# A change to a kernel

A Trainium2 kernel in Tile. Each change is traced through the code before it is run; then its result is given, and at the end why.

## The inputs

From the reference program:

~~~python
D_MODEL = 1024
BATCH = 1
SEQ = 256
DEPTH = 2
DEEPNORM_ALPHA = (2.0 * DEPTH) ** 0.25
DEEPNORM_BETA = (8.0 * DEPTH) ** -0.25
LN_EPS = 1e-5
N_ATTN_HEADS = 8
REL_BUCKETS = 32
REL_MAX_DIST = 2048
A_HEADS = 8
A_HEAD_DIM = D_MODEL // 16
A_WIDTH = A_HEADS * A_HEAD_DIM
A_PATTERNS = ((128, 1), (512, 4), (2048, 16))
A_BLOCK = 128
B_HEADS = 4
B_HEAD_DIM = D_MODEL // 8
B_WIDTH = B_HEADS * B_HEAD_DIM
B_CHUNK = 128
B_CONV = 4
AB_AQ = 0
AB_AK = AB_AQ + A_WIDTH
AB_AV = AB_AK + A_WIDTH
AB_BQ = AB_AV + A_WIDTH
AB_BK = AB_BQ + B_WIDTH
AB_BV = AB_BK + B_WIDTH
AB_BO = AB_BV + B_WIDTH
AB_BI = AB_BO + B_WIDTH
AB_BF = AB_BI + B_HEADS
AB_PROJ = AB_BF + B_HEADS
AB_MIX = A_WIDTH + B_WIDTH
C_HEADS = 8
C_GROUPS = 2
C_HPG = C_HEADS // C_GROUPS
C_HEAD_DIM = D_MODEL // 8
C_WIDTH = C_HEADS * C_HEAD_DIM
CMP_BLOCK = 32
CMP_STRIDE = 16
CMP_HIDDEN = 256
SLC_BLOCK = 64
SLC_TOP_N = 16
WIN = 512
C_QBLOCK = 64
C_OFF_KV = C_WIDTH
C_PROJ = C_OFF_GATE + 3 * C_HEADS
CHUNK = 64
def setup_inputs(seed=0):
    out = dict(first_inputs(seed))
    for name, value in second_inputs(seed + 1).items():
        if name != "x":
            out[name + "_2"] = value
    return out
def setup_inputs(seed=0):
    import zlib
    import numpy as np
    out = dict(_drawn_inputs(seed))
    spreads = {}
    factors = {'rel_bias': 4.0,
     'ab_head_norm': 6.595,
     'c_gate_b': 8.0,
     'c_cmp_pos': 3.538,
     'moe_br_g': 6.474,
     'moe_br_e': 8.0,
     'b_gate_2': 4.577,
     'gla_norm_g_2': 7.397,
     'sgu_ln_g_2': 7.342,
     'sgu_ln_b_2': 8.0,
     'sgu_b_2': 7.096}
    for name, (base, spread) in spreads.items():
        noise = np.random.default_rng([zlib.crc32(name.encode()), seed]).standard_normal(out[name].shape)
        drawn = base * np.exp(spread * noise) if base else spread * noise
        out[name] = jnp.asarray(drawn.astype(out[name].dtype))
    for name, factor in factors.items():
        out[name] = (out[name] * factor).astype(out[name].dtype)
    return out
~~~

## The kernel

This version passes the check below. Parts that the changes do not touch are left out, as marked.

~~~python
import math
from contextlib import ExitStack
import numpy as np
import concourse.bacc as _bacc
import concourse.bass as bass
import concourse.tile as _tile
from concourse import mybir
from concourse._compat import with_exitstack
from concourse.bass_utils import run_bass_kernel_spmd
F32 = mybir.dt.float32
F32R = mybir.dt.float32r
F16 = mybir.dt.float16
# ... lines 13 to 19 left out
PSUM = bass.MemoryType.PSUM
DRAM = bass.MemoryType.DRAM
P = 128
T = 256
D = 1024
KD = 8
# ... lines 26 to 29 left out
N_POOL = 19
POOL_U = ()
# ... lines 32 to 40 left out
def f32(ap):
    return ap.bitcast(F32)
def load_w(K, src, first=0):
    r = [None, None]
    for h in (first, 1 - first):
        r[h] = K.ring.tile([P, 2048], F32, name="w", tag="w")
        K.nc.sync.dma_start(r[h], src[:, h * 2048:(h + 1) * 2048])
    return r
def load_wk(K, src, first=0):
    return [w.rearrange("p (k c) -> p k c", k=4) for w in load_w(K, src, first)]
def split(K, srcs, shape, eng=None):
    eng = eng or K.nc.vector
    wh = K.spl.tile([P] + list(shape), F32R, name="wh", tag="wh")
    wl = K.spl.tile([P] + list(shape), F32R, name="wl", tag="wl")
    n = shape[0] // len(srcs)
    for i, src in enumerate(srcs):
        s = slice(i * n, (i + 1) * n)
        K.nc.scalar.copy(wh[:, s], src)
        eng.tensor_sub(wl[:, s], src, f32(wh[:, s]))
    return wh, wl
def proj_x(K, xh, xl, w, ncg, evac, engs="v"):
    nc = K.nc
    for cg in range(ncg):
        wh, wl = split(K, [v[:, :, cg * P:(cg + 1) * P] for v in w], [KD, P],
                       nc.gpsimd if engs[cg % len(engs)] == "g" else nc.vector)
        ps = K.ps.tile([P, T], F32, name="px", tag="ps")
        for k in range(KD):
            nc.tensor.matmul(ps, wh[:, k], xh[:, k], start=(k == 0), stop=False)
            nc.tensor.matmul(ps, wh[:, k], xl[:, k], start=False, stop=False)
        for k in range(KD):
            nc.tensor.matmul(ps, wl[:, k], xh[:, k], start=False, stop=(k == KD - 1))
        evac(cg, ps)
def mm_t(K, ps, xh, xl, w, n, order=(0, 2, 4, 6)):
    nc = K.nc
    for k0 in order:
        first, last = k0 == order[0], k0 == order[-1]
        wh, wl = split(K, [w[k0 // 4][:, k0 % 4:k0 % 4 + 2]], [2, n])
        for t in range(2):
            tt = slice(t * P, (t + 1) * P)
            for k in range(k0, k0 + 2):
                nc.tensor.matmul(ps[t], xh[:, k, tt], wh[:, k - k0], start=first and k == k0, stop=False)
                nc.tensor.matmul(ps[t], xl[:, k, tt], wh[:, k - k0], start=False, stop=False)
            for k in range(k0, k0 + 2):
                nc.tensor.matmul(ps[t], xh[:, k, tt], wl[:, k - k0], start=False,
                                 stop=last and k == k0 + 1)
def proj_t(K, xh, xl, w, n, evac):
    ps = [K.ps.tile([P, n], F32, name=f"pt{t}", tag="ps") for t in range(2)]
# ... lines 88 to 94 stand in the diff
    for t in range(2):
        tt = slice(t * P, (t + 1) * P)
        for i in range(len(ws)):
            ps = K.ps.tile([P, n], F32, name=f"pt{t}", tag="ps")
            for k in range(KD):
                wh, wl = (a[:, k % st] for a in sp[i][k // st])
                nc.tensor.matmul(ps, xh[:, k, tt], wh, start=(k == 0), stop=False)
# ... lines 102 to 107 stand in the diff
    for k in range(KD):
        nc.tensor.matmul(ps, wh[:, k], xh[:, k], start=(k == 0), stop=False)
        nc.tensor.matmul(ps, wh[:, k], xl[:, k], start=False, stop=False)
    for k in range(KD):
        nc.tensor.matmul(ps, wl[:, k], xh[:, k], start=False, stop=(k == KD - 1))
def out_proj(K, yh, yl, src, order=(0, 2, 4, 6)):
    nc = K.nc
    ps = []
    for n in range(2):
        w = load_wk(K, src[n], order[0] // 4)
        ps.append([K.ps.tile([P, 512], F32, name=f"po{n}{t}", tag="ps") for t in range(2)])
        if n == 0:
            mm_t(K, ps[n], yh, yl, w, 512, order)
            continue
        sp = [split(K, [w[k0 // 4][:, k0 % 4:k0 % 4 + 2]], [2, 512]) for k0 in order]
        for t in range(2):
            tt = slice(t * P, (t + 1) * P)
            for i, k0 in enumerate(order):
                for k in (k0, k0 + 1):
                    wh, wl = sp[i][0][:, k - k0], sp[i][1][:, k - k0]
                    nc.tensor.matmul(ps[n][t], yh[:, k, tt], wh, start=(k == order[0]), stop=False)
                    nc.tensor.matmul(ps[n][t], yl[:, k, tt], wh, start=False, stop=False)
                    nc.tensor.matmul(ps[n][t], yh[:, k, tt], wl, start=False, stop=(k == order[-1] + 1))
    return ps
def rstd_of(K, var, n, nm):
    r = K.small.tile([P, n], F32, name="rs" + nm, tag="rs" + nm)
    K.nc.vector.tensor_scalar_add(r, var, EPS)
    K.nc.gpsimd.tensor_tensor(r, r, K.mhalf[:, :n], OP.pow)
    return r
def ln_core(K, z, t, width=1024):
    nc = K.nc
    nb = width // 512
    st = K.small.tile([P, nb, 6], F32, name="bst", tag=f"bst{nb}")
    for b in range(nb):
        nc.vector.bn_stats(st[:, b], z[:, b * 512:(b + 1) * 512])
    mv = K.small.tile([P, 2], F32, name="bmv", tag="bmv")
    nc.vector.bn_aggr(mv, st)
    r = rstd_of(K, mv[:, 1:2], 1, "ln")
    nmr = K.small.tile([P, 1], F32, name="nmr", tag="nmr")
    nc.vector.scalar_tensor_tensor(nmr, mv[:, 0:1], -1.0, r, op0=OP.mult, op1=OP.mult)
    return r, nmr
def make_xt(K, h, x32=None):
    nc = K.nc
    xh = K.xt.tile([P, KD, T], F32R, name="xh", tag="xh")
    xl = K.xt.tile([P, KD, T], F32R, name="xl", tag="xl")
    for t in range(2):
        tt = slice(t * P, (t + 1) * P)
        for k in range(0, KD, 4):
            pool = K.pa if (k // 4 + t) % 2 else K.psu
            ps = pool.tile([P, 4, P], F32, name="pxt", tag="pa" if pool is K.pa else "psu")
            for j in range(4):
                nc.tensor.transpose(ps[:, j], h[:, t, (k + j) * P:(k + j + 1) * P], K.ident)
            nc.scalar.copy(xh[:, k:k + 4, tt], ps)
            nc.vector.tensor_sub(xl[:, k:k + 4, tt], ps, f32(xh[:, k:k + 4, tt]))
            if x32 is not None:
                nc.scalar.copy(x32[:, k:k + 4, tt], ps)
# ... lines 164 to 168 left out
def layer_norm(K, z, gi, need_xt=True, x32=None, both=False):
    nc = K.nc
    gb, bb = K.affine(gi)
    halves = [slice(0, 512), slice(512, 1024)]
    for t in range(2):
        if t and both:
            jk = K.spl.tile([P, D], F32, name="jk", tag="wh")
            mv = K.small.tile([P, 2], F32, name="lnm", tag="lnm")
            nc.scalar.activation(jk, z[:, t], AF.Copy, accum_out=mv[:, 0:1])
            nc.vector.tensor_scalar_mul(mv[:, 0:1], mv[:, 0:1], -1.0 / D)
            nc.scalar.activation(jk, z[:, t], AF.Square, bias=mv[:, 0:1], accum_out=mv[:, 1:2])
            r = K.small.tile([P, 2], F32, name="lnr", tag="lnr")
            nc.vector.tensor_scalar(r[:, 0:1], mv[:, 1:2], 1.0 / D, EPS, op0=OP.mult, op1=OP.add)
            nc.gpsimd.tensor_tensor(r[:, 0:1], r[:, 0:1], K.mhalf[:, :1], OP.pow)
            nc.vector.tensor_mul(r[:, 1:2], r[:, 0:1], mv[:, 0:1])
            for i, bs in enumerate(halves):
                nc.scalar.activation(z[:, t, bs], z[:, t, bs], AF.Identity, bias=r[:, 1:2], scale=r[:, 0:1])
                eng = nc.vector if i == 0 else nc.gpsimd
                eng.tensor_mul(z[:, t, bs], z[:, t, bs], gb[:, bs])
                eng.tensor_add(z[:, t, bs], z[:, t, bs], bb[:, bs])
            continue
        st = K.small.tile([P, 2, 6], F32, name="bst", tag="bst2")
        for b, bs in enumerate(halves):
            nc.vector.bn_stats(st[:, b], z[:, t, bs])
        mv = K.small.tile([P, 2], F32, name="bmv", tag="bmv")
        nc.vector.bn_aggr(mv, st)
        r = rstd_of(K, mv[:, 1:2], 1, "ln")
        nc.vector.scalar_tensor_tensor(z[:, t], z[:, t], mv[:, 0:1], gb, op0=OP.subtract, op1=OP.mult)
        for bs in halves:
            K.normed = nc.vector.scalar_tensor_tensor(z[:, t, bs], z[:, t, bs], r, bb[:, bs],
                                                      op0=OP.mult, op1=OP.add)
    return z, make_xt(K, z, x32) if need_xt else None
def mixer_ab(K, xh, xl, load_consts):
    nc = K.nc
    with ExitStack() as c:
        pool = c.enter_context(K.tc.tile_pool(name="mab", bufs=1))
        wk = c.enter_context(K.tc.tile_pool(name="mabw", bufs=2))
        wg = K.ring.tile([P, 2048], F32, name="w", tag="w").rearrange("p (k c) -> p k c", c=64)[:, 0:KD]
        nc.sync.dma_start(wg, K.A["ab_wg"])
# ... lines 208 to 211 left out
        wq = load_wk(K, K.A["ab_w"][3])
# ... lines 213 to 215 left out
        pg = K.ps.tile([64, T], F32, name="pg", tag="ps")
        proj_small(K, xh, xl, wg, 64, pg)
# ... lines 218 to 221 left out
        nc.scalar.activation(gi, pg[0:4], AF.Identity, bias=gbias[0:4])
        nc.scalar.activation(gf, pg[32:36], AF.Identity, bias=gbias[32:36])
# ... lines 224 to 226 left out
        nc.scalar.activation(e, e, AF.Ln, bias=1.0)
# ... lines 228 to 241 left out
        nc.scalar.activation(sc[:, 128:], M[:, 128:], AF.Exp, bias=m1, scale=-1.0)
# ... lines 243 to 245 left out
        for ch in range(2):
            s = slice(ch * P, (ch + 1) * P)
            pc = K.pa.tile([P, 12], F32, name="pc", tag="pa")
            nc.tensor.transpose(pc[:, 0:4], r[:, s], K.ident[0:4, 0:4])
            nc.tensor.transpose(pc[:, 4:8], em[:, s], K.ident[0:4, 0:4])
            if ch == 1:
                nc.tensor.transpose(pc[:, 8:12], sc[:, s], K.ident[0:4, 0:4])
# ... lines 253 to 256 left out
        def conv(c2, w):
            def evac(cg, ps):
# ... lines 259 to 261 left out
                nc.scalar.copy(xp[:, 3:], ps)
# ... lines 263 to 268 left out
            proj_x(K, xh, xl, w, 4, evac)
# ... lines 270 to 273 left out
        w = load_wk(K, K.A["ab_w"][0])
        proj_x(K, xh, xl, w, 4, lambda cg, ps: nc.scalar.mul(qT[:, cg], ps, 0.125))
        conv(1, load_wk(K, K.A["ab_w"][4]))
        nc.sync.dma_start(K.h, K.A["x"])
        bias = K.ring.tile([P, 2048], F32, name="w", tag="w").rearrange("p (h t) -> p h t", t=T)
        nc.sync.dma_start(bias, K.A["biasraw"])
        nc.vector.tensor_add(bias, bias, cab[:, 5 * P:].unsqueeze(1).to_broadcast([P, 8, T]))
        PT = mem[1][:, 0:1024].rearrange("p (c h t) -> p c h t", c=2, h=4)
        wkc = pool.tile([P, 4], F32, name="gwk")
        for h in range(4):
            pm = K.pa.tile([P, T], F32, name="pm", tag="pa")
            nc.tensor.matmul(pm, cab[0:4, (h + 1) * P:(h + 2) * P], M, start=True, stop=True)
            for ch in range(2):
                nc.vector.tensor_sub(PT[:, ch, h], cab[:, 0:P], pm[:, ch * P:(ch + 1) * P])
                nc.scalar.activation(PT[:, ch, h], PT[:, ch, h], AF.Exp, bias=cols[:, ch, h:h + 1])
# ... lines 289 to 293 left out
        w = load_wk(K, K.A["ab_w"][5])
        proj_t(K, xh, xl, w, 512,
               lambda t, ps: nc.scalar.copy(bv[:, t, :, 0:128], ps.rearrange("p (h v) -> p h v", h=4)))
        scale = 128.0 ** -0.5
        ktok = mem[1][:, 1024:1536].rearrange("p (h k) -> p h k", h=4)
        pk = K.pa.tile([P, 4, P], F32, name="pk", tag="pa")
        for h in range(4):
            nc.tensor.transpose(pk[:, h], bqk[:, 4 + h, 0:P], K.ident)
        nc.scalar.copy(ktok, pk)
        Cst = mem[0][:, 1040:1560].rearrange("p (h v) -> p h v", h=4)
        for h in range(4):
            vw = wk.tile([P, 130], F32, name="vw")
            nc.vector.tensor_scalar_mul(vw, bv[:, 0, h], wkc[:, h:h + 1])
            pC = K.pa.tile([P, 130], F32, name="pC", tag="pa")
            nc.tensor.matmul(pC, ktok[:, h], vw, start=True, stop=True)
            nc.scalar.copy(Cst[:, h], pC)
        qs = mem[1][:, 1536:2048].rearrange("p (h t) -> p h t", h=4)
        pq = K.pa.tile([P, 4, P], F32, name="pqs", tag="pa")
# ... lines 312 to 315 left out
        for ch in range(2):
            s = slice(ch * P, (ch + 1) * P)
            pS = K.pa.tile([P, 4, P], F32, name="pS", tag="pa")
# ... lines 319 to 346 left out
        w = load_wk(K, K.A["ab_w"][1])
        proj_x(K, xh, xl, w, 4, lambda cg, ps: nc.scalar.copy(kT[:, cg], ps))
        w = load_wk(K, K.A["ab_w"][2])
        proj_t(K, xh, xl, w, 512, lambda t, ps: nc.scalar.copy(av[:, t], ps))
        yh = K.yt.tile([P, KD, T], F32R, name="yh", tag="yh")
        yl = K.yt.tile([P, KD, T], F32R, name="yl", tag="yl")
        def attention(hpp):
            PTs = []
            for i in range(2):
# ... lines 356 to 358 left out
                for t in range(2):
                    nk = P * (t + 1)
                    tt = slice(t * P, (t + 1) * P)
                    ps = K.psu.tile([P, 2, nk], F32, name="pl", tag="psu")
# ... lines 363 to 366 left out
                    softmax_rows(K, wk, s, ps, bias[:, 4 * hpp + i:4 * hpp + i + 3:2, T - nk:], 2)
                    pt = K.pa.tile([P, 2, t + 1, P], F32, name="ptr", tag="pa")
                    for a in range(2):
                        for kt in range(t + 1):
                            nc.tensor.transpose(pt[:, a, kt], s[:, a, kt * P:(kt + 1) * P], K.ident)
                    nc.scalar.copy(PTa[:, :, 0:t + 1, tt], pt)
            for a in range(2):
                hp = 2 * hpp + a
                po = K.pa.tile([P, T], F32, name="po", tag="pa")
# ... lines 376 to 382 left out
                nc.scalar.copy(yh[:, hp], po)
                nc.vector.tensor_sub(yl[:, hp], po, f32(yh[:, hp]))
        def gated():
# ... lines 386 to 388 left out
            w = load_wk(K, K.A["ab_w"][6])
            proj_t(K, xh, xl, w, 512, lambda t, ps: nc.scalar.activation(bo[:, t], ps, AF.Sigmoid))
            for ch in range(2):
# ... lines 392 to 395 left out
                py = K.ps.tile([P, 4, P], F32, name="py", tag="ps")
                for h in range(4):
                    nc.tensor.transpose(py[:, h], hs[:, ch, h], K.ident)
                nc.scalar.copy(yh[:, 4:8, s], py)
# ... lines 400 to 403 left out
    return yh, yl
def softmax_rows(K, wk, s, ps, bias, n, gate=None):
    nc = K.nc
    nc.vector.tensor_add(s, ps, bias)
    nm = wk.tile([P, n], F32, name="nm", tag=f"nm{n}")
    sm = wk.tile([P, n], F32, name="sm", tag=f"sm{n}")
    nc.vector.tensor_reduce(nm, s, AX.X, OP.max, negate=True)
    for i in range(n):
        nc.scalar.activation(s[:, i], s[:, i], AF.Exp, bias=nm[:, i:i + 1], accum_out=sm[:, i:i + 1])
    nc.vector.reciprocal(sm, sm)
    if gate is not None:
        nc.vector.tensor_mul(sm, sm, gate)
    nc.vector.tensor_scalar_mul(s[:, 0], s[:, 0], sm[:, 0:1])
    for i in range(1, n):
        nc.scalar.mul(s[:, i], s[:, i], sm[:, i:i + 1])
def mixer_c(K, xh, xl):
    nc, A = K.nc, K.A
    with ExitStack() as c:
        pool = c.enter_context(K.tc.tile_pool(name="mc", bufs=1))
        wk = c.enter_context(K.tc.tile_pool(name="mcw", bufs=2))
        mem = [K.yt.tile([P, 2048], F32, name="mem" + n, tag=n) for n in ("yh", "yl")]
        def sm(shape, name, dt=F32):
            return pool.tile([P] + list(shape), dt, name=name)
        bias = sm([8, T], "biasc")
        nc.sync.dma_start(bias, A["biasraw"])
        mc = K.ring.tile([P, 2048], F32, name="w", tag="w")[:, 0:T]
        nc.sync.dma_start(mc, A["c_mc"])
        nc.vector.tensor_add(bias, bias, mc.unsqueeze(1).to_broadcast([P, 8, T]))
        cb = sm([2, 8, 16], "cb")
        nc.sync.dma_start(cb, A["c_cbias"])
        cm = sm([2, 2, 16], "cm")
        nc.sync.dma_start(cm, A["c_cmask"])
        for t in range(2):
            nc.vector.tensor_add(cb[:, t], cb[:, t], cm[:, 0, t].unsqueeze(1).to_broadcast([P, 8, 16]))
        pos = sm([2, 32], "pos")
        nc.sync.dma_start(pos, A["c_pos"])
        w2 = mem[0][:, 1536:2048].rearrange("p (a c n) -> p a c n", a=2, c=2)
        nc.sync.dma_start(w2, A["c_w2"])
        gb = pool.tile([24, 1], F32, name="gbc")
        nc.sync.dma_start(gb, A["c_gb"])
        wg = K.ring.tile([P, 2048], F32, name="w", tag="w")[:, 0:192].rearrange("p (k c) -> p k c", c=24)
        nc.sync.dma_start(wg, A["c_wg"])
# ... lines 446 to 462 stand in the diff
            proj_x(K, xh, xl, w, 4, lambda cg, ps: nc.scalar.mul(qT[:, 4 * b + cg], ps, P ** -0.5))
        for b in range(2):
            proj_x(K, xh, xl, wkv[b], 2, lambda cg, ps, b=b: nc.scalar.copy(kT[:, b, cg], ps))
        q_proj(0)
        cT = mem[0][:, 0:1024].rearrange("p (c t) -> p c t", c=4)
        w = load_wk(K, A["c_w"][2])
        proj_x(K, xh, xl, w, 4, lambda cg, ps: nc.scalar.copy(cT[:, cg], ps))
        hid = sm([2, 2, 32], "hid")
        kc = sm([32], "kc")
        vc = sm([2, P], "vc")
        for kd in range(2):
            tp = mem[1][:, kd * 1024:(kd + 1) * 1024].rearrange("p (c n) -> p c n", c=32)
            nc.vector.memset(tp[:, :, 30:32], 0.0)
            for o in range(2):
                nc.vector.tensor_add(
                    tp[:, 16 * o:16 * o + 16, 0:30].rearrange("p c (g n) -> p c g n", g=2),
                    cT[:, 2 * kd:2 * kd + 2, 16 * o:16 * o + 240].rearrange("p g (n c) -> p c g n", c=16),
                    pos[:, kd, 16 * o:16 * o + 16].unsqueeze(2).unsqueeze(3).to_broadcast([P, 16, 2, 15]))
            ph = K.ps.tile([P, T], F32, name="ph", tag="ps")
            for b in range(4):
                w1 = K.ring.tile([P, 2048], F32, name="w", tag="w")
                nc.sync.dma_start(w1, A["c_w1"][kd, b])
                w1 = w1.rearrange("p (c n) -> p c n", c=8)
                for j in range(8):
                    q = 32 * (j % 4)
                    nc.tensor.matmul(ph[q:q + 32], tp[:, 8 * b + j], w1[:, j],
                                     start=(b == 0 and j < 4), stop=(b == 3 and j >= 4))
            part = pool.tile([P, T], F32, name="part", tag="gT")
            nc.scalar.copy(part, ph)
            for cc in range(2):
                pq = K.ps.tile([P, 32], F32, name="pq", tag="ps")
                nc.tensor.matmul(pq, part[:, cc * P:(cc + 1) * P], K.c_qsum, start=True, stop=True)
                nc.scalar.activation(hid[:, kd, cc], pq, AF.Gelu_apprx_tanh)
        pk = K.ps.tile([P, 32], F32, name="pkc", tag="ps")
        for cc in range(2):
            nc.tensor.matmul(pk, w2[:, 0, cc], hid[:, 0, cc], start=(cc == 0), stop=(cc == 1))
        nc.scalar.copy(kc, pk)
        hr = mem[0][:, 1024:1536].rearrange("p (c g j n) -> p c g j n", c=2, g=2, j=4)
        nc.vector.memset(hr, 0.0)
        for cc in range(2):
            for j in range(4):
                nc.vector.tensor_copy(hr[:, cc, :, j, 0:15],
# ... lines 505 to 510 left out
        nc.scalar.copy(vc, pv)
        yh = K.yt.tile([P, KD, T], F32R, name="yh", tag="yh")
        yl = K.yt.tile([P, KD, T], F32R, name="yl", tag="yl")
        def scores(h):
            g = h // 4
            PTa = K.spl.tile([P, 2, 2, T], F32, name="PTa", tag="wh")
            for t in range(2):
                nk = P * (t + 1)
                tt = slice(t * P, (t + 1) * P)
                ps = K.psu.tile([P, 2, nk], F32, name="pl", tag="psu")
# ... lines 521 to 523 left out
                softmax_rows(K, wk, s, ps, bias[:, h, T - nk:].unsqueeze(1).to_broadcast([P, 2, nk]), 2,
                             gt[:, t, 8 + h:17 + h:8])
                pt = K.pa.tile([P, 2, t + 1, P], F32, name="ptr", tag="pa")
                for b in range(2):
                    for kt in range(t + 1):
                        nc.tensor.transpose(pt[:, b, kt], s[:, b, kt * P:(kt + 1) * P], K.ident)
                nc.scalar.copy(PTa[:, :, 0:t + 1, tt], pt)
            return PTa
        def mix(h, PTa):
# ... lines 533 to 540 left out
            nc.scalar.copy(yh[:, h], po)
            nc.vector.tensor_sub(yl[:, h], po, f32(yh[:, h]))
        pcT = sm([2, T], "pcT")
        def compressed(g):
            for t in range(2):
# ... lines 546 to 560 left out
                nc.vector.tensor_mul(mx, mx, gt[:, t, 4 * g:4 * g + 4])
                pc = wk.tile([P, 4, 32], F32, name="pc")
                nc.vector.memset(pc[:, :, 16:32], 0.0)
                nc.vector.tensor_mul(pc[:, :, 0:16], s, mx.unsqueeze(2).to_broadcast([P, 4, 16]))
                pt = K.pa.tile([P, P], F32, name="ptc", tag="pa")
                nc.tensor.transpose(pt, pc.rearrange("p h n -> p (h n)"), K.ident)
                nc.scalar.copy(pcT[:, g, tt], pt)
# ... lines 568 to 579 left out
def moe(K, l, xh, xl):
    nc, A, tc = K.nc, K.A, K.tc
    with ExitStack() as c:
# ... lines 583 to 591 left out
        def sm(shape, name, dt=F32):
            return mp.tile([P] + list(shape), dt, name=name)
# ... lines 594 to 598 left out
        wc = K.spl.tile([P, KD, 48], F32R, name="wc", tag="wh")
        nc.scalar.copy(wc[:, :, 0:24], wr)
        nc.gpsimd.tensor_sub(wc[:, :, 24:48], wr, f32(wc[:, :, 0:24]))
        lg = sm([2, 24], "lg")
        plg = K.ps.tile([P, 2, 48], F32, name="plg", tag="ps")
        for t in range(2):
            tt = slice(t * P, (t + 1) * P)
            for k in range(KD):
                nc.tensor.matmul(plg[:, t], xh[:, k, tt], wc[:, k], start=(k == 0), stop=False)
                nc.tensor.matmul(plg[:, t, 0:24], xl[:, k, tt], wc[:, k, 0:24], start=False, stop=(k == KD - 1))
        nc.vector.tensor_add(lg, plg[:, :, 0:24], br.unsqueeze(1).to_broadcast([P, 2, 24]))
        nc.vector.tensor_add(lg, lg, plg[:, :, 24:48])
        xth = [K.spl.tile([P, D], F32R, name="xth", tag="wh") for _ in range(2)]
        xtl = [K.spl.tile([P, D], F32R, name="xtl", tag="wl") for _ in range(2)]
        for t in range(2):
            nc.scalar.copy(xth[t], K.h[:, t])
# ... lines 615 to 627 left out
        for t in range(2):
            nc.scalar.activation(ge, lg[:, t, 0:4], AF.Exp, bias=ng[:, t:t + 1], accum_out=gs[:, t:t + 1])
# ... lines 630 to 704 left out
        def dispatch(s, g, tag="xh", tag_s="st"):
# ... lines 706 to 709 left out
            sel = K.spl.tile([P, 2, T], F32R, name="sel", tag="wh")
# ... lines 711 to 715 left out
            for k in range(0, KD, 2):
# ... lines 717 to 724 left out
                else:
                    nc.scalar.copy(xc[:, k:k + 2], ps)
            st = mw.tile([P, 2, T], F32R, name="st", tag=tag_s, bufs=2 if tag_s == "st" else 1)
            gs = mw.tile([P, 2, 2], F32, name="gs", tag="g" + tag_s)
            for t in range(2):
                sgs = K.spl.tile([P, 2, T], F32, name="sg", tag="wl")
# ... lines 731 to 734 left out
                ps = K.pa.tile([P, 2, P], F32, name="psg", tag="pa")
                for q in range(2):
                    nc.tensor.transpose(ps[:, q], sgs[:, 0, q * P:(q + 1) * P], K.ident)
# ... lines 738 to 741 left out
        def pair(of, i, load):
# ... lines 743 to 757 left out
            pt = K.pa.tile([P, 4, P], F32, name="pht", tag="pa")
            ht = mw.tile([P, 4, P], F32, name="ht", bufs=1)
            for i in range(2):
                c = slice(i * T, (i + 1) * T)
                nc.vector.tensor_mul(hh[:, c], gu[1][:, c], hh[:, c])
                for k in range(2 * i, 2 * i + 2):
                    nc.tensor.transpose(pt[:, k], hh[:, k * P:(k + 1) * P], K.ident)
                nc.scalar.copy(ht[:, 2 * i:2 * i + 2], pt[:, 2 * i:2 * i + 2])
            py = [K.ps.tile([P, 512], F32, name=f"py{n}", tag="ps") for n in range(2)]
# ... lines 767 to 775 left out
            yh = K.spl.tile([P, 2, 512], F32R, name="yh", tag="wh")
            yl = K.spl.tile([P, 2, 512], F32R, name="yl", tag="wl")
# ... lines 778 to 793 left out
        c1 = K.spl.tile([P, 8, 16], F32, name="c1", tag="wl")
        c2 = K.spl.tile([P, 8, 16], F32, name="c2", tag="wl")
# ... lines 796 to 818 left out
            for j in range(4):
                with ExitStack() as ic:
                    if j:
                        ic.enter_context(tc.If(rv > 2 * j))
                    if j == 2:
                        over = dispatch(so, 1, "xl")
                    def load(m, e, h, j=j):
                        wt = page()
                        u = 2 * j + e
                        nc.gpsimd.indirect_dma_start(
                            out=wt, out_offset=None, in_=A[m].rearrange("l e p (h c) -> (l e p h) c", h=2),
                            in_offset=bass.IndirectOffsetOnAxis(ap=rows[:, h, u:u + 1], axis=0))
                        return wt
                    pair(over, j % 2, load)
def mixer_g(K, l, xh, xl):
    nc, A = K.nc, K.A
    with ExitStack() as c:
        pool = c.enter_context(K.tc.tile_pool(name=f"mg{l}", bufs=1))
        wk = c.enter_context(K.tc.tile_pool(name=f"mgw{l}", bufs=2))
        yh = K.yt.tile([P, KD, T], F32R, name="yh", tag="yh")
        yl = K.yt.tile([P, KD, T], F32R, name="yl", tag="yl")
        def sm(shape, name, dt=F32, p=P):
            return pool.tile([p] + list(shape), dt, name=name)
        wgu = sm([T], "wgu", p=32)
        nc.sync.dma_start(wgu, A["g_wgu"][l])
        bg = sm([2], "bg")
        nc.sync.dma_start(bg, A["g_bg"][l])
        wa = K.ring.tile([P, 2048], F32, name="w", tag="w")[:, 0:256].rearrange("p (k c) -> p k c", c=32)
        nc.sync.dma_start(wa, A["g_wa"][l])
        gn = sm([P], "gn")
        nc.sync.dma_start(gn, A["g_gn"][l].to_broadcast([P, P]))
        sl = sm([2, 512], "sln")
        nc.sync.dma_start(sl[:, 0], A["g_sln"][l, 0:1].to_broadcast([P, 512]))
        nc.sync.dma_start(sl[:, 1], A["g_sln"][l, 1:2].to_broadcast([P, 512]))
        ws = sm([4, P], "ws")
        nc.sync.dma_start(ws, A["g_ws"][l])
        nc.vector.memset(ws[64:P, :, 0:64], 0.0)
        bs = sm([4], "bs")
        nc.sync.dma_start(bs, A["g_bs"][l])
        lm = sm([7, P], "lm", U8)
        lf = wk.tile([P, 7, P], F32, name="lf", bufs=1)
# ... lines 860 to 875 stand in the diff
        nc.scalar.activation(e, e, AF.Exp)
        nc.scalar.activation(e, e, AF.Ln, bias=1.0)
        nc.vector.tensor_scalar_min(xg, xg, 0.0)
        nc.vector.tensor_sub(xg, xg, e)
        b = e
        for j in range(2):
            nc.vector.tensor_tensor_scan(b[:, j], xg[:, j], xg[:, j], 0.0, op0=OP.add, op1=OP.bypass)
        qT = sm([2, T], "gqT")
        kT = sm([2, T], "gkT")
        w = load_wk(K, A["g_w"][l, 0])
        def evac(cg, ps):
            if cg < 2:
                nc.scalar.mul(qT[:, cg], ps, 0.125)
            else:
                nc.scalar.copy(kT[:, cg - 2], ps)
        proj_x(K, xh, xl, w, 4, evac)
        vg = sm([2, 512], "vg")
        w = load_wk(K, A["g_w"][l, 4])
        proj_t(K, xh, xl, w, 512, lambda t, ps: nc.scalar.activation(vg[:, t], ps, AF.Gelu))
        u = sm([2, 512], "gu")
        w = load_wk(K, A["g_w"][l, 3])
        proj_t(K, xh, xl, w, 512, lambda t, ps: nc.scalar.activation(u[:, t], ps, AF.Gelu))
        at = [sm([2, 2, P], f"at{i}") for i in range(2)]
        ao = [sm([2, P], f"ao{i}") for i in range(2)]
        qe = [sm([2, T], f"qe{i}") for i in range(2)]
        ke = [sm([2, T], f"ke{i}") for i in range(2)]
        for i in range(2):
            nc.vector.memset(qe[i], 0.0)
            nc.vector.memset(ke[i], 0.0)
        def scores(q, k, i):
            ps = K.pa.tile([P, 2, 2, P], F32, name="pga", tag="pa")
            r = slice(64 * i, 64 * i + 64)
            for t in range(2):
                for j in range(2):
                    tt = slice(t * P, (t + 1) * P)
                    nc.tensor.matmul(ps[:, t, j], k[r, j, tt], q[r, j, tt], start=True, stop=True)
            return ps
        for i in range(2):
            ps = scores(qT, kT, i)
            nc.vector.tensor_mul(at[i].rearrange("p t j c -> p (t j) c"), ps.rearrange("p t j c -> p (t j) c"),
                                 K.ident.unsqueeze(1).to_broadcast([P, 4, P]))
        for lv in range(8):
# ... lines 918 to 931 left out
            for i in range(2):
# ... lines 933 to 937 left out
                else:
                    ps = K.pa.tile([P, 2, P], F32, name="pgo", tag="pa")
# ... lines 940 to 943 left out
        for t in range(2):
            r, nmr = ln_core(K, vg[:, t], t, 512)
            nc.scalar.activation(vg[:, t], vg[:, t], AF.Identity, bias=nmr, scale=r)
            nc.vector.tensor_mul(vg[:, t], vg[:, t], sl[:, 0])
            nc.vector.tensor_add(vg[:, t], vg[:, t], sl[:, 1])
            ps = K.pa.tile([P, 4, P], F32, name="psv", tag="pa")
            for g in range(4):
                nc.tensor.matmul(ps[:, g], ws[:, g], vg[:, t, g * P:(g + 1) * P], start=True, stop=True)
# ... lines 952 to 956 left out
            py = K.pa.tile([P, 4, P], F32, name="py", tag="pa")
            for g in range(4):
                nc.tensor.transpose(py[:, g], u[:, t, g * P:(g + 1) * P], K.ident)
            nc.scalar.copy(yh[:, 4:8, tt], py)
            nc.vector.tensor_sub(yl[:, 4:8, tt], py, f32(yh[:, 4:8, tt]))
        on = sm([2, 4, P], "on")
        for t in range(2):
            po = K.pa.tile([P, 4, P], F32, name="pgov", tag="pa")
# ... lines 965 to 980 left out
        w = load_wk(K, A["g_w"][l, 2])
        proj_t(K, xh, xl, w, 512,
               lambda t, ps: nc.scalar.activation(sr[:, t].rearrange("p h v -> p (h v)"), ps, AF.Silu))
        for t in range(2):
            nc.vector.tensor_mul(sr[:, t], sr[:, t], on[:, t])
            tt = slice(t * P, (t + 1) * P)
            py = K.pa.tile([P, 4, P], F32, name="py", tag="pa")
            for h in range(4):
                nc.tensor.transpose(py[:, h], sr[:, t, h], K.ident)
            nc.scalar.copy(yh[:, 0:4, tt], py)
# ... lines 991 to 995 left out
TG = 16
NG = T // TG
# ... lines 998 to 1012 left out
def peer(K, l, xh, xl, x32, n_ahead):
    nc, A, tc = K.nc, K.A, K.tc
    NB = P // 2
    with ExitStack() as c:
        pa = c.enter_context(tc.tile_pool(name=f"pe{l}", bufs=1))
# ... lines 1018 to 1021 left out
        pick = pa.tile([P, 3, T], F32, name="pick")
        ids = pa.tile([P, NS], I32, name="ids")
        nc.gpsimd.iota(ids, pattern=[[P, NS]], base=l * P * P, channel_multiplier=1)
        top = pa.tile([P, 2, NS], F32, name="top")
        pos = pa.tile([P, NS], I32, name="pos")
        bad = pa.tile([1, 1], I32, name="bad")
        H = {}
        def u_phase(b):
# ... lines 1030 to 1033 left out
            for j in range(2):
# ... lines 1035 to 1038 left out
                else:
                    wh, wl = split(K, [w[:, j]], [KD, P], nc.gpsimd if b < N_POOL or b in POOL_U else nc.vector)
                    for k in range(KD):
                        nc.tensor.matmul(o, wh[:, k], xh[:, k], start=(k == 0), stop=False)
                        nc.tensor.matmul(o, wh[:, k], xl[:, k], start=False, stop=False)
                    for k in range(KD):
                        nc.tensor.matmul(o, wl[:, k], xh[:, k], start=False, stop=(k == KD - 1))
# ... lines 1046 to 1053 left out
        def gates(grp, mode, pc):
            t0, q0 = 8 * grp, 8 * grp % TG
            if q0 == 0:
                G["st"] = pc.tile([P, P, TG], F32, name="st")
            st = G["st"]
            o1 = K.spl.tile([P, 8, P], F32, name="o1", tag="wh")
            o2 = K.spl.tile([P, 8, P], F32, name="o2", tag="wl")
            if mode >= 2:
                nc.vector.tensor_tensor(o2, K.c_i128.unsqueeze(1).to_broadcast([P, 8, P]),
                                        pick[:, 1, t0:t0 + 8].unsqueeze(2).to_broadcast([P, 8, P]),
                                        OP.is_equal)
            for q in range(2):
                pool = K.ps if grp >= G_EARLY else K.pa
                ps = pool.tile([P, 4, P], F32, name="pG", tag="ps" if grp >= G_EARLY else "pa")
                for j in range(4 * q, 4 * q + 4):
                    i1, i2, g = (pick[:, n, t0 + j:t0 + j + 1] for n in range(3))
                    if mode < 2:
                        nc.gpsimd.tensor_scalar(o2[:, j], K.c_i128, i2, None, OP.is_equal)
                    if mode in (1, 2):
                        nc.vector.tensor_scalar(o1[:, j], K.c_i128, i1, g, op0=OP.is_equal, op1=OP.mult)
                    else:
                        nc.scalar.activation(o1[:, j], K.c_i128, AF.Abs, bias=i1, scale=-1.0)
                        nc.scalar.activation(o1[:, j], o1[:, j], AF.Relu, bias=g, scale=-2.0)
                    nc.tensor.matmul(ps[:, j % 4], o2[:, j], o1[:, j], start=True, stop=True)
                nc.scalar.copy(st[:, :, q0 + 4 * q:q0 + 4 * q + 4].rearrange("p i t -> p t i"), ps)
            if q0 + 8 == TG:
                nc.sync.dma_start(gd[t0 // TG], st.rearrange("p i t -> p (i t)"))
                t, tm = t0 // P, top[:, t0 // P]
                if t0 % P < TG:
                    nc.vector.tensor_reduce(tm, st[:, 0:NS], AX.X, OP.max)
                else:
                    gm = pc.tile([P, NS], F32, name="gm", bufs=1)
                    nc.vector.tensor_reduce(gm, st[:, 0:NS], AX.X, OP.max)
                    nc.vector.tensor_tensor(tm, tm, gm, OP.max)
        def sort(pc):
            mk = K.spl.tile([P, 4, NS], F32, name="smk", tag="wh")
# ... lines 1090 to 1096 left out
            cs = K.spl.tile([P, 4, NS], F32, name="scs", tag="wl")
            mf = mk.rearrange("p c n -> p (c n)")
            nc.vector.tensor_tensor_scan(cs.rearrange("p c n -> p (c n)"), mf, mf, 0.0, op0=OP.add, op1=OP.bypass)
            before = pc.tile([P, 4], F32, name="before", bufs=1)
# ... lines 1101 to 1104 left out
            pp = K.pa.tile([P, 2, 4], F32, name="ppn", tag="pa")
# ... lines 1106 to 1125 left out
        with tc.tile_pool(name=f"peb{l}", bufs=1) as pb, tc.tile_pool(name=f"pebw{l}", bufs=1) as pw, \
                tc.tile_pool(name=f"pec{l}", bufs=2) as pc:
            kT = pb.tile([P, 2, P], F32, name="kT")
            nc.sync.dma_start(kT, A["p_k"][l])
            wq = [load_wk(K, A["p_wq"][l, ch]) for ch in range(2)]
# ... lines 1131 to 1133 left out
            def score():
                qT, ps, cg, ch = waiting.pop()
                for t in range(2):
                    nc.tensor.matmul(ps[t][:, cg], qT[:, t * P:(t + 1) * P], kT[:, cg % 2],
                                     start=True, stop=True)
                    if cg == 3:
                        nc.scalar.copy(S[t][:, 4 * ch:4 * ch + 4], ps[t])
            for ch in range(4):
                ps = [K.pa.tile([P, 4, P], F32, name=f"pss{t}", tag="pa") for t in range(2)]
                def evac(cg, pq):
                    qT = pw.tile([P, T], F32, name="pqT", bufs=4)
                    nc.scalar.copy(qT, pq)
# ... lines 1146 to 1148 left out
                with K.tc.issue_after(K.normed.ins):
                    proj_x(K, xh, xl, wq[ch], 4, evac, WQ_ENGS[ch])
                if ch < 2:
                    wq.append(load_wk(K, A["p_wq"][l, ch + 2]))
# ... lines 1153 to 1156 left out
            I = pb.tile([P, 2, 2, 8, 16], U32, name="I")
# ... lines 1158 to 1164 left out
            for t in range(2):
# ... lines 1166 to 1184 left out
                g = pw.tile([P, 8, 16], F32, name="pg")
# ... lines 1186 to 1223 left out
                pp = K.pa.tile([P, 3, P], F32, name="ppk", tag="pa")
                for n, a in enumerate((i1, i2, g)):
                    nc.tensor.transpose(pp[:, n], a.rearrange("p h k -> p (h k)"), K.ident)
                nc.scalar.copy(pick[:, :, t * P:(t + 1) * P], pp)
                if t == 0:
                    for grp in range(G_EARLY):
                        gates(grp, 0, pc)
# ... lines 1231 to 1234 left out
            for grp in range(G_EARLY, T // 8):
                gates(grp, G_MODES[(grp - G_EARLY) % len(G_MODES)], pc)
# ... lines 1237 to 1244 left out
        with tc.tile_pool(name=f"peg{l}", bufs=2) as pg:
            for b in range(NB):
                if b % 4 == 0:
                    gt = pg.tile([P, NG, 8 * TG], F32, name="gt")
                    nc.sync.dma_start(gt, gd[:, :, b * 2 * TG:(b + 4) * 2 * TG].rearrange("g p c -> p g c"))
                a = H[b]
                o = (b % 4) * 2 * TG
                if b < NB - 1:
                    parts = [(a[:, :, h, 0:P].rearrange("p b (g t) -> p b g t", t=TG),
                              gt[:, h * NG // 2:(h + 1) * NG // 2, o:o + 2 * TG].rearrange("p g (b t) -> p b g t", b=2))
                             for h in range(2)]
                else:
                    parts = [(a[:, j, :, 0:P].rearrange("p h (g t) -> p h g t", t=TG),
                              gt[:, :, o + j * TG:o + j * TG + TG].rearrange("p (h g) t -> p h g t", h=2))
# ... lines 1259 to 1280 left out
            at = pv.tile([P, 2, 2 * HALF], F32, name="at", bufs=6)
# ... lines 1282 to 1291 left out
        def add(acc, a, w, tiles, first, last):
# ... lines 1293 to 1295 left out
            nc.scalar.copy(ah[:, 0:n], a)
            nc.vector.tensor_sub(al[:, 0:n], a, f32(ah[:, 0:n]))
            vh, vl = split(K, [w], [D])
# ... lines 1299 to 1315 left out
            return [[K.ps.tile([P, 512], F32, name=f"acc{t}{n}", tag="ps") for n in range(2)] for t in range(2)]
# ... lines 1317 to 1353 left out
def const_table():
# ... lines 1355 to 1358 left out
    c["ident"] = np.eye(P)
# ... lines 1360 to 1377 left out
def prepare(I):
    A = {}
# ... lines 1380 to 1389 left out
    wg = np.zeros((KD, P, 64), np.float32)
    wg[:, :, 0:4] = w[:, 3584:3588].reshape(KD, P, 4)
    wg[:, :, 32:36] = w[:, 3588:3592].reshape(KD, P, 4)
    A["ab_wg"] = np.ascontiguousarray(wg.transpose(1, 0, 2))
    gb = np.zeros((64, 1), np.float32)
    g = np32(I["ab_gate_b"])[0]
    gb[0:4, 0] = g[:4]
    gb[32:36, 0] = g[4:]
    A["ab_gb"] = gb
# ... lines 1399 to 1431 left out
        A[k] = np.ascontiguousarray(v.reshape(2, 16, kk, P, -1).transpose(0, 1, 3, 2, 4)).reshape(2, 16, P, 4096)
    w = np32(I["w_in_2"])
    cut = [(0, 512), (512, 1024), (1024, 1536), (1552, 2064), (2064, 2576)]
    A["g_w"] = np.stack([np.stack([lay_w(w[l][:, a:b])[0] for a, b in cut]) for l in range(2)])
    wa = np.zeros((2, P, KD, 32), np.float32)
    wa[:, :, :, 0:16] = w[:, :, 1536:1552].reshape(2, KD, P, 16).transpose(0, 2, 1, 3)
    A["g_wa"] = wa
    wgu = np.zeros((2, 32, T), np.float32)
    wgu[:, 0:16] = np32(I["w_gate_up_2"])
    A["g_wgu"] = wgu
# ... lines 1442 to 1463 left out
def tile_model(ctx, tc, A, out, stop=None, tap=None):
    nc = tc.nc
    K = Ctx()
    K.nc, K.tc, K.A = nc, tc, A
    cp = ctx.enter_context(tc.tile_pool(name="const", bufs=1))
    K.small = ctx.enter_context(tc.tile_pool(name="small", bufs=2))
    K.hp = ctx.enter_context(tc.tile_pool(name="hp", bufs=1))
    K.xt = ctx.enter_context(tc.tile_pool(name="xt", bufs=1))
    K.spl = ctx.enter_context(tc.tile_pool(name="spl", bufs=4))
    first = ctx.enter_context(ExitStack())
    K.ring = first.enter_context(tc.tile_pool(name="ring0", bufs=RING))
    K.ps = ctx.enter_context(tc.tile_pool(name="ps", bufs=4, space=PSUM))
    K.pa = ctx.enter_context(tc.tile_pool(name="pa", bufs=2, space=PSUM))
    K.psu = ctx.enter_context(tc.tile_pool(name="psu", bufs=2, space=PSUM))
    K.h = K.hp.tile([P, 2, D], F32, name="h", tag="h")
# ... lines 1479 to 1486 left out
    K.ident = K.c_ident
    to = cp.tile([P, 2, P], BF16, name="to")
    K.tri, K.one = to[:, 0], to[:, 1]
    K.mhalf = cp.tile([P, 4], F32, name="mhalf")
    nc.vector.memset(K.mhalf, -0.5)
    def affine(i):
        gb = K.ring.tile([P, 2048], F32, name="w", tag="w").rearrange("p (a d) -> p a d", d=D)
        nc.sync.dma_start(gb[:, 0], A["affR"][i, 0:1].to_broadcast([P, D]))
        nc.sync.dma_start(gb[:, 1], A["affR"][i, 1:2].to_broadcast([P, D]))
        return gb[:, 0], gb[:, 1]
    K.affine = affine
    xh = K.xt.tile([P, KD, T], F32R, name="xh", tag="xh")
    xl = K.xt.tile([P, KD, T], F32R, name="xl", tag="xl")
    for k in range(0, KD, 2):
        nc.scalar.copy(xh[:, k:k + 2], xin[:, k:k + 2])
# ... lines 1502 to 1511 left out
            return True
        return False
    with tc.tile_pool(name="yt0", bufs=1) as K.yt:
        def consts():
            nc.sync.dma_start(cst, A["consts"])
            w = K.ring.tile([P, 2048], F32, name="w", tag="w")[:, 0:T]
            nc.sync.dma_start(w, A["c_to"])
            nc.gpsimd.tensor_copy(to.rearrange("p a b -> p (a b)"), w)
        yh, yl = mixer_ab(K, xh, xl, consts)
        ps = out_proj(K, yh, yl, A["ab_wo"], (4, 6, 0, 2))
        resid(ps)
    K.h, (xh, xl) = layer_norm(K, K.h, 0)
    if done("h0a"):
        return
    moe(K, 0, xh, xl)
    K.h, (xh, xl) = layer_norm(K, K.h, 1, both=True)
    if done("h0b"):
        return
    with tc.tile_pool(name="yt1", bufs=1) as K.yt:
        yh, yl = mixer_c(K, xh, xl)
        ps = out_proj(K, yh, yl, A["c_wo"])
        resid(ps)
    K.h, (xh, xl) = layer_norm(K, K.h, 2)
    if done("h1a"):
        return
    moe(K, 1, xh, xl)
    first.close()
    K.ring = ctx.enter_context(tc.tile_pool(name="ring", bufs=7))
    K.h, _ = layer_norm(K, K.h, 3, need_xt=False, both=True)
    if done("h1b"):
        return
    K.h, (xh, xl) = layer_norm(K, K.h, 4, both=True)
    if done("hin"):
        return
    for l in range(2):
        with tc.tile_pool(name=f"yg{l}", bufs=1) as K.yt:
            yh, yl = mixer_g(K, l, xh, xl)
            ps = out_proj(K, yh, yl, A["g_wo"][l], (4, 6, 0, 2))
            resid(ps)
        with tc.tile_pool(name=f"x32{l}", bufs=1) as xp:
            x32 = xp.tile([P, KD, T], F32, name="x32f")
            K.h, (xh, xl) = layer_norm(K, K.h, 5 + 2 * l, x32=x32)
# ... lines 1554 to 1560 stand in the diff
            return
    for t in range(2):
        for bs in (slice(0, 512), slice(512, 1024)):
            nc.sync.dma_start(out[:, t, bs], K.h[:, t, bs])
def build(nc, A, stop=None):
    aps = {n: nc.dram_tensor(n, a.shape, mybir.dt.from_np(a.dtype), kind="ExternalInput").ap()
           for n, a in A.items()}
    out = nc.dram_tensor("out", (P, 2, D), F32, kind="ExternalOutput").ap()
    with _tile.TileContext(nc) as tc:
        tile_model(tc, aps, out, stop)
def kernel(**I):
    A = prepare(I)
    nc = _bacc.Bacc("TRN2", target_bir_lowering=False, num_devices=1)
    build(nc, A)
    r = run_bass_kernel_spmd(nc, [A], core_ids=[0])
    o = np.asarray(r.results[0]["out"])
    return np.ascontiguousarray(o.transpose(1, 0, 2)).reshape(1, T, D)
~~~

## The check

Each version is built for the chip and then run in the instruction-level simulator with its race detector on. The run must end, and the outputs must be finite and agree with the reference within bounds. A version can fail by a data race, a semaphore race, a deadlock, NaN or inf, wrong values, a read of memory that it has not written, or a refusal by the build. The simulator fills memory that was never written with NaN and refuses most reads of bytes that still belong to an earlier tile. Tile gives a tile its slot at its first write; tiles of one tag take their slots in the order in which the code first writes them, while other ready work may be reordered; a deadlock over slots is found when the kernel is built.

## Change 1, to the kernel above

~~~diff
--- before.py
+++ after.py
@@ -88,7 +88,7 @@
     mm_t(K, ps, xh, xl, w, n)
     for t in range(2):
         evac(t, ps[t])
-def proj_tiles(K, xh, xl, ws, n, evac):
+def proj_tiles(K, xh, xl, ws, n, evac, between):
     nc = K.nc
     st = 1024 // n
     sp = [[split(K, [w[k0 // 4][:, k0 % 4:k0 % 4 + st]], [st, n]) for k0 in range(0, KD, st)] for w in ws]
@@ -102,6 +102,8 @@
                 nc.tensor.matmul(ps, xl[:, k, tt], wh, start=False, stop=False)
                 nc.tensor.matmul(ps, xh[:, k, tt], wl, start=False, stop=(k == KD - 1))
             evac(i, t, ps)
+        if t == 0:
+            between()
 def proj_small(K, xh, xl, w, n, ps):
     nc = K.nc
     wh, wl = split(K, [w], [KD, n])
@@ -446,17 +448,18 @@
         kT = sm([2, 2, T], "kT")
         v = sm([2, 2, T], "v")
         wkv = [load_wk(K, A["c_w"][3 + b]) for b in range(2)]
+        gt = sm([2, 24], "gt")
+        def gates():
+            pg = K.ps.tile([24, T], F32, name="pgc", tag="ps")
+            proj_small(K, xh, xl, wg, 24, pg)
+            gT = pool.tile([P, T], F32, name="gT", tag="gT")[0:24]
+            nc.scalar.activation(gT, pg, AF.Sigmoid, bias=gb)
+            pgt = K.pa.tile([P, 2, 24], F32, name="pgt", tag="pa")
+            for t in range(2):
+                nc.tensor.transpose(pgt[:, t], gT[:, t * P:(t + 1) * P], K.ident[0:24, 0:24])
+            nc.scalar.copy(gt, pgt)
         proj_tiles(K, xh, xl, [[u[:, :, 256:] for u in w] for w in wkv], 256,
-                   lambda b, t, ps: nc.scalar.copy(v[:, t, b], ps))
-        gt = sm([2, 24], "gt")
-        pg = K.ps.tile([24, T], F32, name="pgc", tag="ps")
-        proj_small(K, xh, xl, wg, 24, pg)
-        gT = pool.tile([P, T], F32, name="gT", tag="gT")[0:24]
-        nc.scalar.activation(gT, pg, AF.Sigmoid, bias=gb)
-        pgt = K.pa.tile([P, 2, 24], F32, name="pgt", tag="pa")
-        for t in range(2):
-            nc.tensor.transpose(pgt[:, t], gT[:, t * P:(t + 1) * P], K.ident[0:24, 0:24])
-        nc.scalar.copy(gt, pgt)
+                   lambda b, t, ps: nc.scalar.copy(v[:, t, b], ps), gates)
         qT = sm([8, T], "qT")
         def q_proj(b):
             w = load_wk(K, A["c_w"][b])
@@ -860,16 +863,17 @@
         nc.sync.dma_start(lf, A["g_lm"])
         nc.vector.tensor_copy(lm, lf)
         v = sm([2, 512], "gv")
-        proj_tiles(K, xh, xl, [load_wk(K, A["g_w"][l, 1])], 512, lambda i, t, ps: nc.scalar.copy(v[:, t], ps))
-        pa = K.ps.tile([32, T], F32, name="pa", tag="ps")
-        proj_small(K, xh, xl, wa, 32, pa)
-        aT = sm([T], "aT", p=32)
-        nc.scalar.copy(aT, pa)
         xg = sm([2, T], "xg")
-        for j in range(2):
-            pl = K.ps.tile([P, T], F32, name="plg", tag="ps")
-            nc.tensor.matmul(pl, wgu[:, j * P:(j + 1) * P], aT, start=True, stop=True)
-            nc.scalar.activation(xg[:, j], pl, AF.Identity, bias=bg[:, j:j + 1])
+        def decays():
+            pa = K.ps.tile([32, T], F32, name="pa", tag="ps")
+            proj_small(K, xh, xl, wa, 32, pa)
+            aT = sm([T], "aT", p=32)
+            nc.scalar.copy(aT, pa)
+            for j in range(2):
+                pl = K.ps.tile([P, T], F32, name="plg", tag="ps")
+                nc.tensor.matmul(pl, wgu[:, j * P:(j + 1) * P], aT, start=True, stop=True)
+                nc.scalar.activation(xg[:, j], pl, AF.Identity, bias=bg[:, j:j + 1])
+        proj_tiles(K, xh, xl, [load_wk(K, A["g_w"][l, 1])], 512, lambda i, t, ps: nc.scalar.copy(v[:, t], ps), decays)
         e = sm([2, T], "eg")
         nc.vector.tensor_scalar_mul(e, xg, -1.0)
         nc.vector.tensor_tensor(e, e, xg, OP.min)
@@ -1554,7 +1558,7 @@
             if done(f"g{l}a"):
                 return
             peer(K, l, xh, xl, x32, N_AHEAD)
-        K.h, xs = layer_norm(K, K.h, 6 + 2 * l, need_xt=(l == 0), both=True)
+        K.h, xs = layer_norm(K, K.h, 6 + 2 * l, need_xt=(l == 0), both=False)
         if l == 0:
             xh, xl = xs
         if done(f"g{l}b"):
~~~

### Trace

**Step 1. The diff, hunk by hunk.**
- `proj_tiles` gains a parameter `between`, and `if t == 0: between()` stands inside the `t` loop, after the `i` loop. It touches whatever `between` uses while the tiles in `sp` are alive.
- `mixer_c`: the gate projection moves into `gates()`, which is passed as `between`. It touches tag `ps` (`pg`), tags `wh`/`wl` (through `proj_small`), `gT`, `pa` (`pgt`) and `gt`.
- `mixer_g`: the decay projection moves into `decays()`, which is passed as `between`. It touches tag `ps` (`pa`, then two `pl`), tags `wh`/`wl`, `aT` and `xg`.
- `tile_model`: the layer norm after `peer` goes from `both=True` to `both=False`, so its second half takes the `bn_stats` branch.

**Step 2. Call sites and names.** The printed calls of `proj_tiles` are the two in the diff, and both now pass five fixed arguments plus `between`. In `mixer_c`, `gates` reads `wg` and `gb`, both loaded by `nc.sync.dma_start` above, and `gt` is made before the closure. In `mixer_g`, `decays` reads `wa`, `wgu` and `bg`, loaded at the top of the function, and fills `xg`, which `tensor_scalar_mul(e, xg, -1.0)` reads after `proj_tiles` returns. Every name has its writer before its first read in code order.

**Step 3. How many split tiles are alive when `between()` runs in `mixer_c`?** The call has `n = 256`, so `st = 1024 // 256 = 4`. `range(0, KD, st)` is 0, 4. With two entries in `ws`, the comprehension makes 2 x 2 = 4 calls of `split`, and each takes one `wh` and one `wl`:
- `sp[0][0]`: wh1, wl1
- `sp[0][1]`: wh2, wl2
- `sp[1][0]`: wh3, wl3
- `sp[1][1]`: wh4, wl4

The pool is `K.spl = ... tile_pool(name="spl", bufs=4)`, so each tag has four slots. Once those four splits are written, both tags are full.

When is each of them last read? The matmul loop is `for t in range(2)`, then `for i`, then `for k`, with operands from `sp[i][k // st]`. At t = 0, i = 0, k = 0..3 read wh1/wl1 and k = 4..7 read wh2/wl2; i = 1 reads wh3/wl3 and wh4/wl4. At t = 1 the same four pairs are read again, so no pair is finished after t = 0. The earliest release is that of wh1/wl1, after the matmul of t = 1, i = 0, k = 3.

**Step 4. What does `gates()` ask for at that point?** Its first lines are `pg = K.ps.tile([24, T], ..., tag="ps")` and `proj_small(K, xh, xl, wg, 24, pg)`. The second opens with `wh, wl = split(K, [w], [KD, n])`, which takes wh5 and wl5. The first write of wh5 is `K.nc.scalar.copy(wh[:, s], src)`, and it needs a slot in tag `wh`. Four slots are held, so it has to wait for the release of wh1, which depends on the t = 1 matmuls.

Those matmuls stand later in the code. Standing later is not yet a cycle, because ready work on TensorE may be scheduled ahead of work that is not ready. So the question is whether t = 1, i = 0 can be moved in front of the gate matmuls.

**Step 5. Can the t = 1 matmuls go first?** They write `ps = K.ps.tile([P, n], F32, name=f"pt{t}", tag="ps")`, and `pg` has the same tag in the same pool. Order of the first writes in tag `ps`, as the code has it:
1. t = 0, i = 0: tile A
2. t = 0, i = 1: tile B
3. `pg`, by the first matmul of `proj_small`
4. t = 1, i = 0: tile C
5. t = 1, i = 1: tile D

Tiles of one tag get their first writes in that order, so C may not be written before `pg`. Four `ps` slots do not help, because the order holds even where a slot is free. The first write of `pg` is `nc.tensor.matmul(ps, wh[:, k], xh[:, k], start=(k == 0), ...)` with `wh` = wh5.

The chain is then:
- wh5's first write waits for the release of wh1.
- The release of wh1 waits for the t = 1, i = 0 matmuls, k = 0..3, into C.
- C's first write comes after `pg`'s first write.
- `pg`'s first write reads wh5.

It closes on itself. In the version before, `pg` and its split came after `proj_tiles`, so C and D were written first and wh1 came free. The move creates the cycle.

**Step 6. Can an earlier release break it?** The `evac` copies read only the PSUM tiles, and they free A and B, not a `wh` slot. The slot count of `wh` does not change with tile size: the gate split of [8, 24] is small, but it still takes a whole slot of the tag. The tiles wh1 to wh4 are all first written before wh5 in code order, so wh5 cannot take a slot ahead of one of them. Nothing in the printed lines gives wh5 another tag or pool.

**Step 7. `mixer_g`, the same question.** Here `n = 512`, so `st = 2`, `range(0, 8, 2)` gives four splits and `ws` has one entry: again four `wh` and four `wl`. At t = 0 all are read, and at t = 1 all are read again. `decays()` takes `pa` in tag `ps` and then a fifth split for `wa`. The t = 1 tile follows `pa` and both `pl` in tag `ps`. The same cycle appears, and `mixer_c` meets it first.

**Step 8. Remaining places, briefly.** The PSUM operands keep to permitted engines: `nc.scalar.activation(gT, pg, ...)` and `nc.scalar.copy(gt, pgt)` run on ScalarE, which the Trainium skill's PSUM page allows to read PSUM. Accumulation groups of `pg` and of the t tiles lie in separate tiles of one bank each, so one group's first matmul does not clear another's written-bits.

In the last hunk, `both=False` sends t = 1 through `bn_stats`, `bn_aggr` and `rstd_of`, the path t = 0 already takes, with `bst2`, `bmv` and `gb`/`bb` from `K.affine`. It computes the same normalisation, and values and legality hold.

**Step 9. Weighing.** One fault decides. On every schedule that keeps the first-write order of tag `ps`, the fifth `wh` split needs a slot that only the t = 1 matmuls release, and those must follow the gate matmul that reads the fifth split. It is met first in `mixer_c` and again in `mixer_g`. A cycle over slots is found while the kernel is built, so no values are reached. The forecast is a deadlock.

Verdict before the run: it deadlocks (chance of passing: 3 in 100).

### Result

The version deadlocked.

~~~text
DeadlockException: Deadlock detected!
Tile pc_4615 (needed by I-4616, InstMemset from kernel.py::566) is waiting for a slot of tag 'pc' (without tag= or offset=, a tile's tag is its name) of pool 'mcw' (bufs=2); all of that tag's slots are held by pc_4345, pc_4367.
Tile wh_3721 (needed by I-3723, InstTensorCopy from kernel.py::58) is waiting for a slot of tag 'wh' (without tag= or offset=, a tile's tag is its name) of pool 'spl' (bufs=4); all of that tag's slots are held by wh_3652, wh_3656, wh_3660, wh_3664.
Tile w_4217 (needed by I-4218, InstDMACopy from kernel.py::487) is waiting for a slot of tag 'w' (without tag= or offset=, a tile's tag is its name) of pool 'ring0' (bufs=10); all of that tag's slots are held by w_3639, w_3643, w_3645, w_3647, w_3649, w_3936, w_3938, w_4068, w_4070, w_4207.
If the tiles on a line above must be live at the same time, raise bufs= for their tag or give some of them another tag.
  line 1578, in kernel: build(nc, A)
  line 1573, in build: with _tile.TileContext(nc) as tc:
~~~

## Trying a fix

Steps 3 to 5 found this: `wh_3721` is the fifth split, and `wh_3652` to `wh_3664` are the four in `sp`. Its pair needs a slot outside tags `wh` and `wl`. One ring tile holds both without a new allocation; step 7's place in `mixer_g` is mended alike.

~~~diff
--- before.py
+++ after.py
@@ -49,8 +49,11 @@
 def load_wk(K, src, first=0):
     return [w.rearrange("p (k c) -> p k c", k=4) for w in load_w(K, src, first)]
-def split(K, srcs, shape, eng=None):
+def split(K, srcs, shape, eng=None, tiles=None):
     eng = eng or K.nc.vector
-    wh = K.spl.tile([P] + list(shape), F32R, name="wh", tag="wh")
-    wl = K.spl.tile([P] + list(shape), F32R, name="wl", tag="wl")
+    if tiles is None:
+        wh = K.spl.tile([P] + list(shape), F32R, name="wh", tag="wh")
+        wl = K.spl.tile([P] + list(shape), F32R, name="wl", tag="wl")
+    else:
+        wh, wl = tiles
     n = shape[0] // len(srcs)
     for i, src in enumerate(srcs):
@@ -105,7 +108,12 @@
         if t == 0:
             between()
-def proj_small(K, xh, xl, w, n, ps):
+def proj_small(K, xh, xl, w, n, ps, own=False):
     nc = K.nc
-    wh, wl = split(K, [w], [KD, n])
+    tiles = None
+    if own:
+        r = K.ring.tile([P, 2048], F32R, name="w", tag="w")[:, 0:2 * KD * n]
+        r = r.rearrange("p (a k c) -> p a k c", a=2, k=KD)
+        tiles = (r[:, 0], r[:, 1])
+    wh, wl = split(K, [w], [KD, n], tiles=tiles)
     for k in range(KD):
         nc.tensor.matmul(ps, wh[:, k], xh[:, k], start=(k == 0), stop=False)
@@ -452,5 +460,5 @@
         def gates():
             pg = K.ps.tile([24, T], F32, name="pgc", tag="ps")
-            proj_small(K, xh, xl, wg, 24, pg)
+            proj_small(K, xh, xl, wg, 24, pg, True)
             gT = pool.tile([P, T], F32, name="gT", tag="gT")[0:24]
             nc.scalar.activation(gT, pg, AF.Sigmoid, bias=gb)
@@ -867,5 +875,5 @@
         def decays():
             pa = K.ps.tile([32, T], F32, name="pa", tag="ps")
-            proj_small(K, xh, xl, wa, 32, pa)
+            proj_small(K, xh, xl, wa, 32, pa, True)
             aT = sm([T], "aT", p=32)
             nc.scalar.copy(aT, pa)
~~~

The small split no longer waits for the t = 1 matmuls, so `pg` and `pa` can be written in turn. It fills 384 or 512 of 2048 columns of one more ring tile. In `mixer_c` five ring tiles (`wg` and four of `wkv`) may be held before it, of ten slots; in `mixer_g` three of seven. No later ring load is needed to free it. Some risk stays in left-out ring users and in the float32r view of a ring slot. Chance of passing: 88 in 100.

The patched version passed the check.

The build now ends and the values agree, so the cycle over `wh` is gone in the printed code; the patched version was not run on a chip. The patch cures the fault and keeps both closures between the passes. "Without a new allocation" is false: `K.ring.tile` allocates one more tile, though in existing slots of tag `w`. "Needs a slot outside tags `wh` and `wl`" is too strict: the message also names a higher `bufs=`, which was not tried here. It gives up one ring slot until the small matmuls end, and later loads of that tag are first written after the split. The `mixer_g` edit was not tested alone.

## Why change 1 failed

The deciding rule comes from the check's text: Tile gives a tile its slot at its first write, and tiles of one tag are first written in code order. Before the change, the gate and decay projections followed `proj_tiles`, so the second pass was written first and its matmuls released the split tiles that the small projection then took.

On a chip. The build stops while the instructions are being ordered, so no program exists and nothing reaches a chip.

The trace in hindsight. The cause was right, and steps 3 to 5 decided it. Recounted, 2 x 2 = 4 splits against `bufs=4` holds, and so do the four splits of `mixer_g`.

Step 2 is false at "five fixed arguments plus `between`": both calls pass six (`K`, `xh`, `xl`, weights, `n`, evac) plus `between`. The verdict does not rest on it.

The result settles the `mixer_c` cycle. The second cycle named in step 7, in `mixer_g`, was not shown by a run of its own; the patched version does not have it, because `decays()` also passes `True` and so takes its split from the ring. No deciding step used left-out lines.

To carry over. When a block is moved between two passes that reuse live tiles, count the slots those tiles hold in each tag the block needs, then check whether the later pass must come after a write in the block that waits for such a slot, for instance because its tiles share a tag with a tile that the block writes first.
